# A change to a kernel

A Trainium2 kernel in Tile. Each change is traced through the code before it is run; then its result is given, and at the end why.

## The inputs

From the reference program:

~~~python
D_MODEL = 1024
BATCH = 1
SEQ = 256
DEPTH = 2
GLA_HEADS = 4
GLA_DK = 64
GLA_DV = 128
GLA_RANK = 16
GLA_TAU = 16.0
GLA_CHUNK = 64
DIFF_HEADS = 4
DIFF_DH = 64
DIFF_DV = 2 * DIFF_DH
Q_BLOCK = 128
A_QK = GLA_HEADS * GLA_DK
A_V = GLA_HEADS * GLA_DV
B_QK = DIFF_HEADS * 2 * DIFF_DH
B_V = DIFF_HEADS * DIFF_DV
EVEN_IN = 2 * A_QK + 2 * A_V + GLA_RANK + 2 * B_QK + B_V
EVEN_MIX = A_V + B_V
DIL_PATTERNS = ((128, 1), (512, 4), (2048, 16))
DIL_GROUPS = 3
DIL_HEADS = 4
DIL_DH = 128
ODD_IN = DIL_GROUPS * 3 * DIL_HEADS * DIL_DH
ODD_MIX = DIL_HEADS * DIL_DH
D_FF = 2816
CONV_W = 3
EPS = 1e-6
N_EVEN = (DEPTH + 1) // 2
N_ODD = DEPTH // 2
HEAD_DIM = 64
D_MIX = D_MODEL
DN_HEADS = 6
DN_WIDTH = DN_HEADS * HEAD_DIM
FX_HEADS = 6
FX_WIDTH = FX_HEADS * HEAD_DIM
POOL_GROUPS = 4
POOL_WIDTH = D_MIX - DN_WIDTH - FX_WIDTH
POOL_GROUP_DIM = POOL_WIDTH // POOL_GROUPS
POOL_WINDOWS = (2, 4, 8, 16)
CONV_WIDTH = 4
DN_CHUNK = 64
FX_BLOCK = 128
N_EXPERTS = 8
TOP_K = 2
def setup_inputs(seed=0):
    out = dict(first_inputs(seed))
    for name, value in second_inputs(seed + 1).items():
        if name != "x":
            out[name + "_2"] = value
    return out
def setup_inputs(seed=0):
    import zlib
    import numpy as np
    out = dict(_drawn_inputs(seed))
    spreads = {}
    factors = {'ev_gla_gain': 4.326,
     'ev_dq_gain': 3.449,
     'ev_dk_gain': 3.798,
     'ev_lq1': 3.946,
     'ev_lk1': 8.0,
     'ev_diff_gain': 3.469,
     'od_q_gain': 8.0,
     'od_k_gain': 8.0,
     'ffn_conv_b': 4.644,
     'dn_onorm_2': 4.983,
     'fx_qnorm_2': 7.998,
     'fx_knorm_2': 8.0,
     'ev_lk2': 3.254,
     'pool_scale_2': 4.501,
     'norm2_2': 3.708}
    for name, (base, spread) in spreads.items():
        noise = np.random.default_rng([zlib.crc32(name.encode()), seed]).standard_normal(out[name].shape)
        drawn = base * np.exp(spread * noise) if base else spread * noise
        out[name] = __import__('jax').numpy.asarray(drawn.astype(out[name].dtype))
    for name, factor in factors.items():
        out[name] = (out[name] * factor).astype(out[name].dtype)
    return out
~~~

## The kernel

This version passes the check below. Parts that the changes do not touch are left out, as marked.

~~~python
import numpy as np
import concourse.bass as bass
import concourse.tile as tile
from concourse import mybir
F32 = mybir.dt.float32
F32R = mybir.dt.float32r
BF16 = mybir.dt.bfloat16
I32 = mybir.dt.int32
AF = mybir.ActivationFunctionType
OP = mybir.AluOpType
AX = mybir.AxisListType.X
P = 128
S = 256
D = 1024
KT = D // P
DFF = 2816
FT = DFF // P
NE = 8
DE = 1536
EPS = 1e-6
NEG = -1e30
RAW_BUFS = 3
W_BUFS = 5
# ... lines 24 to 27 left out
MAN = {mybir.EngineType.PE}
TMP_BUFS = 3
MORE = {"mo": (0, 0), "f": (0, 4), "sw": (0, 4), "ev": (1, 1), "od": (1, 1)}
MP = 800
BK = 16
NB = P // BK
BLK = P * BK + BK
TH = P * P + P
# ... lines 36 to 42 stand in the diff
def rows_b(v):
    return np.repeat(v.reshape(1, -1), P, axis=0)
def units_cols(w, kper, c):
    k, n = w.shape
    kt = k // P
    a = w.reshape(kt // kper, kper, P, n // c, c).transpose(3, 0, 2, 1, 4)
    return np.ascontiguousarray(a).reshape(n // c * (kt // kper), P, kper * c)
# ... lines 50 to 54 left out
def tables(i):
    parts, out = [], {}
    def add(name, a, group):
        PRM[group, name] = (sum(p.shape[1] for p in parts), a.shape[1])
        parts.append(np.asarray(a, np.float32))
# ... lines 60 to 64 left out
    neg = lambda keep: np.where(keep, 0.0, NEG)
    two = lambda v: np.concatenate([v, v]).reshape(P, 1)
    tok = np.arange(S)
    add("ident", np.eye(P), "com")
# ... lines 69 to 96 left out
    qc, qb, kc, kb = (np.zeros((P, 6)) for _ in range(4))
# ... lines 98 to 111 left out
    for g, w in enumerate((2, 4, 8, 16)):
# ... lines 113 to 139 left out
    add("rtr", np.ascontiguousarray(i["router_2"][0].reshape(KT, P, NE).transpose(1, 0, 2)).reshape(P, -1), "mo")
    n = np.arange(NE)
    add("low8", rows_b(np.stack([n[None, :] < n[:, None]] * 2).astype(np.float32)), "mo")
    add("tri", np.concatenate([p < j, np.ones((P, P))], 1), "mo")
    add("slot", rows_b(np.arange(2 * CAP + P)), "mo")
    done("mo")
    return {"tab_" + k: v for k, v in out.items()}
HY = dict(dz=1152, da=1536, fq=1548, fk=1932, fv=2316, ff=2700, px=2706)
EV = dict(aq=0, ak=256, av=512, ag=1024, ar=1536, bq=1552, bk=2064, bv=2576)
def pack(i):
    gains = [i[n][l] for n, l in (("norm_mix", 0), ("norm_ffn", 0), ("norm_mix", 1), ("norm_ffn", 1), ("norm1_2", 0),
                                  ("norm2_2", 0), ("norm1_2", 1), ("norm2_2", 1))]
    a = {**tables(i), "gains": np.ascontiguousarray(np.stack([cols_t(g) for g in gains], 1)), "x": np.ascontiguousarray(i["x"].reshape(2, P, D))}
# ... lines 153 to 157 left out
    a["ev_o"] = units_cols(i["ev_w_out"][0], 2, D)
    for l in range(2):
        a[f"up{l}"] = units_cols(
            np.ascontiguousarray(i["ffn_w_up"][l].reshape(D, 2, FT, P).transpose(0, 2, 1, 3)).reshape(D, -1), 8, 256)
        a[f"dn{l}"] = units_cols(i["ffn_w_down"][l], 2, D)
    a["od_b"] = units_cols(i["od_w_in"][0], 4, 512)
    a["od_o"] = units_cols(i["od_w_out"][0], 2, D)
    for l in range(2):
        w = i["w_in_2"][l]
        small = np.zeros((D, P), np.float32)
# ... lines 168 to 173 left out
        a[f"hy_o{l}"] = units_cols(i["w_out_2"][l], 2, D)
    pair = lambda g, u, n: units_cols(
        np.ascontiguousarray(np.stack([g.reshape(D, n, P), u.reshape(D, n, P)], 2)).reshape(D, -1), 8, 256)
    a["fg_u"] = pair(i["ffn_gate_2"][0], i["ffn_up_2"][0], FT)
    a["fg_d"] = units_cols(i["ffn_down_2"][0], 2, D)
    g, u = (i[f"moe_{n}_2"][0] for n in ("gate", "up"))
    a["mo_h"] = np.concatenate([units_cols(np.ascontiguousarray(w[0, :, :512]), 4, 512) for w in (g, u)])
# ... lines 181 to 186 stand in the diff
    nc = tc.nc
    V, T, A, G = nc.vector, nc.tensor, nc.scalar, nc.gpsimd
    on = lambda s: stages is None or s in stages
    from contextlib import ExitStack
    from functools import partial
    with ExitStack() as es:
        pool = lambda name, **k: es.enter_context(tc.tile_pool(name=name, bufs=1, **k))
# ... lines 194 to 196 left out
        def ps(tag="sm", dt=F32):
            return pp.tile([P, 512], dt, tag=tag, name=tag, bufs=4)
# ... lines 199 to 204 left out
        def pr(name, lo=0, n=None):
            g = "com" if ("com", name) in PRM else tabs["now"]
            o, w = PRM[g, name]
            return tabs[g][:, o + lo : o + (w if n is None else lo + n)]
        x = cp.tile([P, 2, D], F32, name="x")
        nc.sync.dma_start(x[:, 0], a["x"][0])
        gains = cp.tile([P, 8, KT], F32, name="gains")
        nc.scalar.dma_start(gains, a["gains"])
        table_load(cp, "com")
        ident = pr("ident")
# ... lines 215 to 217 left out
        V.tensor_copy(identb, ident)
# ... lines 219 to 221 left out
        def after(inst, prev):
            if prev is not None:
                tc.add_manual_dep(
                    inst.ins, prev.name,
                    mybir.DependencyInfo(mybir.DependencyClass.NoSync, mybir.DependencyReason.DATA),
                    reason="order of the activation tables")
# ... lines 228 to 233 left out
        def wbuf(tag, n, dt, bufs):
            sp, extra, at = more_bufs.get(tag, (None, 0, 0))
            more_bufs[tag] = (sp, extra, (at + 1) % (bufs + extra))
            if at < bufs:
                return wp.tile([P, n], dt, tag=tag, name=tag, bufs=bufs)
            return sp.tile([P, n], dt, tag=tag, name=tag, bufs=extra)
        def more_weights(sp, raw, w):
            for tag, n in (("raw", raw), ("wh", w), ("wl", w)):
                more_bufs[tag] = (sp, n, 0)
        def wload(src, k, c):
            n = k * c
            raw = wbuf("raw", 2048, F32, RAW_BUFS)
            nc.sync.dma_start(raw[:, :n], src)
            w = []
            for i in range(0, n, n // 2):
                wh, wl = wbuf("wh", 1024, F32R, W_BUFS), wbuf("wl", 1024, F32R, W_BUFS)
                r, h, m = raw[:, i : i + n // 2], wh[:, : n // 2], wl[:, : n // 2]
                A.copy(h, r)
# ... lines 252 to 255 left out
        def mm3(o, lh, ll, rh, rl, first, last):
# ... lines 257 to 259 left out
        def split(oh, ol, src):
            A.copy(oh, src)
            V.tensor_sub(ol, src, oh.bitcast(F32))
# ... lines 263 to 284 left out
        def norm_turn(t, tag):
# ... lines 286 to 290 left out
            for n in range(2):
                p = ps(tag)
                for k in range(4):
                    kk = 4 * n + k
# ... lines 295 to 298 left out
        def proj_steps(src, u, hT, c=512):
            o = [ps("pj") for _ in range(2)]
            for hf in range(2):
                w = wload(src[u + hf], 4, c)
                for t in range(2):
                    s = slice(t * P, (t + 1) * P)
                    for k in range(4):
                        kk = hf * 4 + k
# ... lines 307 to 334 left out
        def head_pairs(src, tag):
# ... lines 336 to 338 left out
            for t in range(2):
                ts_ = slice(t * P, (t + 1) * P)
                for f in range(2):
                    q = o[f][:, t * S : (t + 1) * S]
                    for k in range(KT):
                        for i, (j, v) in enumerate(((0, 0), (0, 1), (1, 0))):
                            T.matmul(q, hT[j][:, k, ts_], w[f][k][v], start=t + k + i == 0, stop=k == KT - 1 and i == 2,
                                     skip_group_check=True)
# ... lines 347 to 351 left out
            p = ps("pj")
# ... lines 353 to 356 left out
        def ending(rows, acc, tag, more, head, late=False):
# ... lines 358 to 370 left out
        class Out:
            def __init__(self, src, units, m, more):
                self.src, self.units, self.m, self.more = src, units, m, more
                self.acc = None
                self.w = []
            def begin(self):
                if self.acc is None:
                    self.acc = [[ps("pj") for _ in range(2)] for _ in range(2)]
# ... lines 379 to 399 left out
        def group_rstd(sp, p, g, n, name, mean=True, i=0):
# ... lines 401 to 407 left out
        def grp(ap, g):
            return ap.rearrange("p (g n) -> p g n", g=g)
# ... lines 410 to 417 left out
        def rest(*gens):
            for g in gens:
                for _ in g:
                    pass
# ... lines 422 to 525 left out
                        po[t] = ps("pj")
# ... lines 527 to 550 left out
                at = sp.tile([P, 4, P], F32, name="at")
# ... lines 552 to 555 left out
                    p = ps("pj")
# ... lines 557 to 562 left out
                        p = ps("pj")
# ... lines 564 to 586 left out
                            p = ps("pj")
# ... lines 588 to 596 left out
                            p = ps("pj")
# ... lines 598 to 685 left out
                def up(f):
                    w = wload(a[f"up{l}"][f], 8, 256)
                    p = ps("pj")
                    for g in range(2):
                        proj_feat(p[:, g * S : (g + 1) * S], w, g, hT)
                    return p
# ... lines 692 to 801 left out
        def hybrid(l, more, head, next_head):
            hT = nrm["h"]
            with ExitStack() as s_:
# ... lines 805 to 815 left out
                    p = ps("pj")
# ... lines 817 to 876 left out
                    mult = sp.tile([P, 2], F32, name="mult")
# ... lines 878 to 971 left out
                    back = scratch.tile([12 * NB * BK * BK], F32, name="back", tag="back")
# ... lines 973 to 1004 left out
                def inverse(t, g):
                    if t:
                        lev = xp.tile([P, 1536], F32, tag=("xTh", "xTl")[g], name="lev", bufs=2)
                        at = {"U": 0, "Am": 384, "Tt": 768, "Q": 1152}
# ... lines 1009 to 1024 left out
                    for s in (16, 32):
                        Tt, Q = lt("Tt"), lt("Q")
                        pt, pq = ps(), ps()
                        for i in range(3):
                            T.matmul(pq[:, i * P : (i + 1) * P], Am[:, i], U[:, i], start=i == 0, stop=True,
                                     skip_group_check=True)
# ... lines 1031 to 1036 left out
                        for i in range(3):
                            T.matmul(pu[:, i * P : (i + 1) * P], Tt[:, i], Q[:, i], start=i == 0, stop=True,
                                     skip_group_check=True)
# ... lines 1040 to 1051 left out
                    for i in range(3):
                        T.matmul(pz[:, i * n : (i + 1) * n], AT[:, i], Y[:, i, :n], start=i == 0, stop=True,
                                 skip_group_check=True)
# ... lines 1055 to 1057 left out
                    for i in range(3):
                        T.matmul(pu[:, i * n : (i + 1) * n], U[:, i], Z[:, i, :n], start=i == 0, stop=True,
                                 skip_group_check=True)
# ... lines 1061 to 1067 left out
                def side_pool():
                    for f in range(2):
# ... lines 1070 to 1075 left out
                        for k in range(2 * f + 2):
                            nx = sp.tile([P, 16 + S], F32, tag="tmp", name="nx", bufs=TMP_BUFS)
                            sh = 1 << k
                            lo = slice(64, P) if k == 2 * f + 1 else slice(0, P)
# ... lines 1080 to 1084 left out
                        y = sp.tile([P, S], F32, tag="py", name="y", bufs=2)
# ... lines 1086 to 1092 left out
                    p = ps("pj")
# ... lines 1094 to 1112 left out
                            p = ps("pj")
# ... lines 1114 to 1126 left out
                        po = ps("pj")
                        for h0 in range(0, 6, 2):
                            s = ps("pj")
# ... lines 1130 to 1144 left out
                            pt = ps("pj")
# ... lines 1146 to 1161 left out
                k0 = chain(keys(0, 0), keys(0, 1), values(0), values(1))
                k1 = chain(keys(1, 0), keys(1, 1))
# ... lines 1164 to 1176 left out
                def state():
# ... lines 1178 to 1184 left out
                    for e in range(2):
                        A.copy(st[half(e), e:6:2], b6(pk[half(e), :384])[:, e::2])
                    V.tensor_copy(wT, grp(pw_[:, :384], 3))
                    yield
                    pv = ps()
                    for f in range(3):
                        T.matmul(pv[:, f * P : (f + 1) * P], wT[:, f], flat(st[:, 2 * f : 2 * f + 2]), start=f == 0,
                                 stop=True, skip_group_check=True)
                    V.tensor_sub(u1, uw1[:, 0], b6(pv[:, :384]))
                    yield
                def dn_out(t):
# ... lines 1196 to 1198 left out
                    for h in range(6):
                        q = po[:, h * 64 : (h + 1) * 64]
                        T.matmul(q, qkT[:, t, h], vn[:, h], start=h == 0, stop=t == 0, skip_group_check=True)
                        if t:
                            T.matmul(q, qd[:, h // 2], st[:, h], start=False, stop=True, skip_group_check=True)
# ... lines 1204 to 1211 left out
                    for f in range(3):
                        T.transpose(p[:, f * P : (f + 1) * P], od[:, f * P : (f + 1) * P], ident)
                    split(mh[:, 0:3, ts_], ml[:, 0:3, ts_], grp(p[:, :384], 3))
                    yield
                out_ = Out(a[f"hy_o{l}"], (2, 3, 1, 0), (mh, ml), more)
                body = out_.body()
                weave([chain(state(), dn_out(1)), dn_out(0)], [body])
                rest(body)
                rest(out_.first_tile())
                return out_.second_tile(next_head)
        def swiglu(more, head, next_head):
            hT = nrm["h"]
            with tc.tile_pool(name="swi", bufs=1) as sp:
                more_weights(sp, *MORE["sw"])
                acc = [[ps() for _ in range(2)] for _ in range(2)]
                def one(f):
                    w = wload(a["fg_u"][f], 8, 256)
                    p = ps("pj")
# ... lines 1230 to 1232 left out
                def mid(f, p):
                    u = sp.tile([P, S], F32, tag="u", name="u", bufs=3)
                    si = A.activation(u, p[:, :S], AF.Silu)
# ... lines 1236 to 1239 left out
                    split(ph[:, 0], pl[:, 0], u)
                    return ph, pl
                return up_down(one, mid, a["fg_d"], acc, more, sp, head, next_head)
        def moe(more, head, next_head):
            hT = nrm["h"]
            with tc.tile_pool(name="moe", bufs=1) as sp:
                table_load(sp, "mo")
                more_weights(sp, *MORE["mo"])
                xh = xp.tile([P, 2, D], F32R, tag="xTh", name="xh", bufs=2)
                xl = xp.tile([P, 2, D], F32R, tag="xTl", name="xl", bufs=2)
                for t in range(2):
                    split_gain([(xh[:, t], xl[:, t], x[:, t], nrm["r", t])])
                slots = pr("slot")
                pos = sp.tile([P, 2, NE], F32, name="pos")
                gates = sp.tile([P, 2, NE], F32, name="gates")
                sel = sp.tile([P, 2, NE], F32, name="sel")
# ... lines 1256 to 1261 stand in the diff
                rl = sp.tile([P, KT, NE], F32R, name="rl")
                split(rh, rl, grp(pr("rtr"), KT))
                def router():
                    p = ps()
                    for k in range(KT):
                        mm3(p[:NE, :S], rh[:, k], rl[:, k], hT[0][:, k], hT[1][:, k], k == 0, k == KT - 1)
                    lgT = sp.tile([NE, S], F32, name="lgT")
                    V.tensor_copy(lgT, p[:NE, :S])
                    yield
                    p = ps()
                    for t in range(2):
                        T.transpose(p[:, t * NE : (t + 1) * NE], lgT[:, t * P : (t + 1) * P], ident[:NE, :NE])
                    V.tensor_copy(lg, grp(p[:, : 2 * NE], 2))
                    sq = lambda name: sp.tile([P, 2, NE, NE], F32, tag="sq8", name=name, bufs=2)
                    d, r = sq("d"), sq("r")
                    V.tensor_tensor(d, lg.unsqueeze(2).to_broadcast([P, 2, NE, NE]),
                                    lg.unsqueeze(3).to_broadcast([P, 2, NE, NE]), op=OP.subtract)
                    low = pr("low8").rearrange("p (t i j) -> p t i j", t=2, i=NE)
                    V.scalar_tensor_tensor(r, d, 0.0, low, op0=OP.is_ge, op1=OP.mult)
                    V.scalar_tensor_tensor(r, d, 0.0, r, op0=OP.is_gt, op1=OP.max)
                    rank = sp.tile([P, 2, NE], F32, name="rank")
                    V.reduce_sum(rank, r, axis=AX)
                    V.tensor_scalar(selb, rank, 2.0, None, op0=OP.is_lt)
                    yield
                    p = ps()
                    T.matmul(p[:, :NE], trib[:, 0], selb[:, 0], start=True, stop=True, skip_group_check=True)
                    for t in range(2):
                        T.matmul(p[:, NE : 2 * NE], trib[:, 1 - t], selb[:, t], start=False, stop=t == 1,
                                 skip_group_check=True)
                    for t in range(2):
                        T.matmul(p[:, 2 * NE : 3 * NE], trib[:, 1], selb[:, t], start=False, stop=t == 1,
                                 skip_group_check=True)
                    V.tensor_scalar(sel, rank, 2.0, None, op0=OP.is_lt)
                    V.tensor_copy(pos, grp(p[:, : 2 * NE], 2))
# ... lines 1296 to 1301 stand in the diff
                    col = [sp.tile([P, 2], F32, name=f"col{i}") for i in range(2)]
                    V.reduce_max(col[0], lg, axis=AX)
                    V.tensor_sub(pb, lg, bc(col[0], NE))
                    A.activation(pb, pb, AF.Exp)
                    V.reduce_sum(col[1], pb, axis=AX)
                    V.reciprocal(col[1], col[1])
                    V.tensor_mul(pb, pb, bc(col[1], NE))
                    V.tensor_mul(pb, pb, sel)
                    V.reduce_sum(col[0], pb, axis=AX)
                    V.reciprocal(col[0], col[0])
                    V.tensor_mul(gates, pb, bc(col[0], NE))
                def first_up(mid):
                    o = {}
                    o[0, 0], o[0, 1] = yield from head
                    w = [wload(a["mo_h"][2 + half], 4, 512) for half in range(2)]
                    for t in range(2):
                        o[1, t] = ps("pj")
                        ts_ = slice(t * P, (t + 1) * P)
                        for half in range(2):
                            for k in range(4):
                                kk = half * 4 + k
                                mm3(o[1, t], hT[0][:, kk, ts_], hT[1][:, kk, ts_], *w[half][k], kk == 0, kk == KT - 1)
                            yield
                    uh = sp.tile([P, 2, 512], F32R, tag="yh", name="uh", bufs=1)
                    ul = sp.tile([P, 2, 512], F32R, tag="yl", name="ul", bufs=1)
                    for t in range(2):
                        u = sp.tile([P, 512], F32, tag="u", name="u", bufs=3)
                        last_silu[0] = A.activation(u, o[0, t], AF.Silu).ins
# ... lines 1330 to 1503 stand in the diff
                 partial(head_rows, a["hy_b1"], 0, 384), partial(head_rows, a["mo_h"], 0, 512), None]
        todo = [i for i in range(len(steps)) if on(i)]
        nrm["at"] = todo[0]
        norm_scale(0)
        norm_turn(0, "sm")
        head = heads[todo[0]]("pj")
        next(head)
# ... lines 1511 to 1519 left out
def kernel(**inputs):
    import concourse.bacc as bacc
    from concourse.bass_utils import run_bass_kernel_spmd
    arrays = pack({k: np.asarray(v) for k, v in inputs.items()})
    nc = bacc.Bacc("TRN2", target_bir_lowering=False, num_devices=1)
    aps = {n: nc.dram_tensor(f"in_{n}", v.shape, mybir.dt.from_np(v.dtype), kind="ExternalInput").ap()
           for n, v in arrays.items()}
    out = nc.dram_tensor("out_x", (2, P, D), F32, kind="ExternalOutput").ap()
    with tile.TileContext(nc, schedule_with_timeline_sim=True) as tc:
        build(tc, aps, out)
    r = run_bass_kernel_spmd(nc, [{f"in_{n}": v for n, v in arrays.items()}], core_ids=[0])
    return r.results[0]["out_x"].reshape(1, S, D)
~~~

## The check

Each version is built for the chip and then run in the instruction-level simulator with its race detector on. The run must end, and the outputs must be finite and agree with the reference within bounds. A version can fail by a data race, a semaphore race, a deadlock, NaN or inf, wrong values, a read of memory that it has not written, or a refusal by the build. The simulator fills memory that was never written with NaN and refuses most reads of bytes that still belong to an earlier tile. Tile gives a tile its slot at its first write; tiles of one tag take their slots in the order in which the code first writes them, while other ready work may be reordered; a deadlock over slots is found when the kernel is built. The race detector takes semaphore waits and drains, with what follows from them, as order. Queue order serves between TensorE's matmuls and transposes, except in the row-tile case below; on another engine it does not order a compute instruction's write after an earlier compute instruction's read, whatever the distance. It also counts as data races, when nothing orders them, two engines on one PSUM bank and 32-partition quadrant, reads included; two matmuls from different row tiles of one tiling mode into one bank and quadrant; and two Pool instructions in which different Q7 cores both read or both write the same 16 partitions, the cores being counted from each operand's start partition. A wait on an engine's compute instruction covers its earlier compute instructions. Most reads of SBUF or PSUM bytes last written under another tensor's name are refused, padding included.

## Change 1, to the kernel above

~~~diff
--- before.py
+++ after.py
@@ -36,7 +36,8 @@
 C32 = 32
 NT = 3
 CAP = C32 * NT
-MW_BUFS = 8
+UP_SLOTS = 9
+DN_SLOTS = 16
 Q = D // 4
 def cols_t(v):
     return np.ascontiguousarray(v.reshape(-1, P).T)
@@ -181,6 +182,43 @@
     a["mo_u"] = np.ascontiguousarray(np.stack([g, u], 1).reshape(NE, 2, KT, P, DE).transpose(0, 2, 1, 3, 4)).reshape(-1, P, DE)
     a["mo_d"] = np.ascontiguousarray(i["moe_down_2"][0]).reshape(-1, P, D)
     return a
+class Hand:
+    def __init__(self):
+        self.ops, self.count, self.wrote, self.read = [], {}, {}, {}
+    def op(self, eng, go, reads=(), writes=(), load=None):
+        waits = {}
+        def need(at):
+            if at[0] != eng:
+                waits[at[0]] = max(waits.get(at[0], 0), at[1])
+        for r in reads:
+            if r in self.wrote:
+                need(self.wrote[r])
+        for w in writes:
+            for at in self.read.get(w) or ([self.wrote[w]] if w in self.wrote else []):
+                need(at)
+        lane, n = (load, 16) if load else (eng, 1)
+        self.count[lane] = self.count.get(lane, 0) + n
+        at = (lane, self.count[lane])
+        for r in reads:
+            self.read.setdefault(r, []).append(at)
+        for w in writes:
+            self.wrote[w], self.read[w] = at, []
+        self.ops.append((eng, waits, go, lane, n))
+    def emit(self, nc, engines, last):
+        sems = {lane: nc.alloc_semaphore("hand" + "".join(str(c) for c in lane if c not in " (),'")) if isinstance(lane, str)
+                else nc.alloc_semaphore("hand_" + "_".join(map(str, lane))) for lane in self.count}
+        for name, e in engines:
+            seen = {}
+            for eng, waits, go, lane, n in self.ops:
+                if eng == name:
+                    for w, v in waits.items():
+                        if v > seen.get(w, 0):
+                            e.wait_ge(sems[w], v)
+                            seen[w] = v
+                    go().then_inc(sems[lane], n)
+            if name == "SP":
+                for lane in last:
+                    e.wait_ge(sems[lane], self.count[lane])
 class Ctx:
     pass
 def build(tc, a, out, stages=None):
@@ -1256,6 +1294,7 @@
                 selb = sp.tile([P, 2, NE], BF16, name="selb")
                 lg = sp.tile([P, 2, NE], F32, name="lg")
                 mosti = sp.tile([P, 1], I32, name="mosti")
+                manyi = sp.tile([P, NE], I32, name="manyi")
                 trib = sp.tile([P, 2, P], BF16, name="trib")
                 V.tensor_copy(trib, grp(pr("tri"), 2))
                 rh = sp.tile([P, KT, NE], F32R, name="rh")
@@ -1296,6 +1335,7 @@
                     most = sp.tile([P, 1], F32, name="most")
                     V.reduce_max(most, p[:, 2 * NE : 3 * NE], axis=AX)
                     V.tensor_copy(mosti, most)
+                    V.tensor_copy(manyi, p[:, 2 * NE : 3 * NE])
                     yield
                 def shares():
                     pb = sp.tile([P, 2, NE], F32, name="pb")
@@ -1330,174 +1370,264 @@
                         V.tensor_mul(u, u, o[1, t])
                         split(uh[:, t], ul[:, t], u)
                     mid[0] = (uh, ul)
-                banks = {}
-                def bank(kind):
-                    b, at = banks[kind]
-                    banks[kind] = (b, (at + 1) % len(b))
-                    return b[at]
-                def experts(base, mid):
-                    oh = sp.tile([P, 2, NE, P], F32R, tag="oh", name="oh")
-                    def places(e):
-                        for t in range(2):
-                            V.tensor_scalar(oh[:, t, e], slots[:, base : base + P], pos[:, t, e : e + 1],
-                                            sel[:, t, e : e + 1], op0=OP.is_equal, op1=OP.mult)
-                    first = (0, 3, NE - 3)
-                    for e in range(3):
-                        places(e)
-                    made, turned, back = {}, {}, {}
-                    def gather(e):
+                first = (0, 3, NE - 3)
+                nk = DE // P
+                H = 2 * Q
+                oh = sp.tile([P, 2, NE, P], F32R, name="oh")
+                uTs = [sp.tile([P, nk, CAP], F32, name=f"uT{i}") for i in range(2)]
+                ohTs = [sp.tile([P, 2, P], F32R, name=f"ohT{i}") for i in range(2)]
+                y = sp.tile([P, D], F32, name="y")
+                class Experts:
+                    def __init__(self, base, mid, op):
+                        self.base, self.mid, self.op, self.many = base, mid, op, None
+                        self.at = {"up": 0, "dn": 0, "us": 0, "u": 0, "d": 0}
+                        self.made, self.where = {}, {}
+                        self.order, self.busy = [("u", 0, j) for j in range(UP_SLOTS)], set()
+                    def more(self):
+                        d, u = [("d", 0, j) for j in range(nk)], [("u", 0, j) for j in range(UP_SLOTS, 2 * KT)]
+                        self.order, d = self.order + d[:4], d[4:]
+                        while u or d:
+                            self.order += u[:1] + d[:1]
+                            u, d = u[1:], d[1:]
+                        for e in range(1, NE):
+                            self.order += [("u", e, j) for j in range(2 * KT)]
+                            if e > 1:
+                                self.order += [("d", e - 1, j) for j in range(nk)]
+                        self.order += [("d", NE - 1, j) for j in range(nk)]
+                        self.feed()
+                    def ring(self, name, n):
+                        i = self.at[name]
+                        self.at[name] = (i + 1) % n
+                        return i
+                    def bank(self, kind):
+                        return ("up", self.ring("up", 6)) if kind == "up" else ("dn", self.ring("dn", 2))
+                    def feed(self):
+                        while self.order:
+                            kind, e, j = self.order[0]
+                            slot = (kind, self.at[kind])
+                            if slot in self.busy:
+                                return
+                            self.order.pop(0)
+                            self.ring(kind, UP_SLOTS if kind == "u" else DN_SLOTS)
+                            self.busy.add(slot)
+                            self.where[kind, e, j] = slot
+                            if kind == "u":
+                                lo = 512 if e in self.mid else 0
+                                dst, src = ups[slot[1]][:, : 2 * (DE - lo) // 2], a["mo_u"][e * KT * 2 + j][:, lo:]
+                            else:
+                                dst, src = dns[slot[1]], a["mo_d"][e * nk + j]
+                            self.op("SP", lambda dst=dst, src=src: nc.sync.dma_start(dst, src), (), [slot], load=slot)
+                    def used(self, slots):
+                        self.busy -= set(slots)
+                        self.feed()
+                    def third(self, e, go):
+                        if self.many is None:
+                            return go()
+                        with T.If(self.many[e] > 2 * C32):
+                            go()
+                    def places(self):
+                        for e in range(NE):
+                            for t in range(2):
+                                V.tensor_scalar(oh[:, t, e], slots[:, self.base : self.base + P], pos[:, t, e : e + 1],
+                                                sel[:, t, e : e + 1], op0=OP.is_equal, op1=OP.mult)
+                    def gather(self, e):
                         for k0 in range(0, KT, 2):
                             for k in (k0, k0 + 1):
-                                p = bank("up")[:, : 3 * CAP]
-                                for n, (t, part) in enumerate((t, part) for t in range(2) for part in (xh, xl)):
-                                    T.matmul(p, part[:, t, k * P : (k + 1) * P], oh[:, t, e : e + 3, :CAP], start=n == 0, stop=n == 3)
+                                b = self.bank("up")
+                                p = banks[b][:, : 3 * CAP]
+                                def go(k=k, p=p):
+                                    for n, (t, part) in enumerate((t, part) for t in range(2) for part in (xh, xl)):
+                                        i = T.matmul(p, part[:, t, k * P : (k + 1) * P], oh[:, t, e : e + 3, :CAP], start=n == 0, stop=n == 3)
+                                    return i
+                                self.op("PE", go, (), [b])
                                 o, g = xg[k // 4][:, k % 4], nrm["g"][:, k : k + 1]
-                                A.activation(o, grp(p, 3), AF.Copy, scale=g) if k % 2 else V.tensor_scalar_mul(o, grp(p, 3), g)
+                                if k % 2:
+                                    self.op("ACT", lambda o=o, p=p, g=g: A.activation(o, grp(p, 3), AF.Copy, scale=g), [b], [("xg", k)])
+                                else:
+                                    self.op("DVE", lambda o=o, p=p, g=g: V.tensor_scalar_mul(o, grp(p, 3), g), [b], [("xg", k)])
                             yield
-                    def product(o, l, w, first, last):
-                        T.matmul(o, l, w, start=first, stop=last, skip_group_check=True)
-                    def up(e):
-                        lo = 512 if e in mid else 0
-                        n = (DE - lo) // 4
-                        o = [[bank("up") for _ in range(2)] for _ in range(NT)]
+                    def up(self, e):
+                        n = (DE - (512 if e in self.mid else 0)) // 4
+                        o = [[self.bank("up") for _ in range(2)] for _ in range(NT)]
                         for k in range(KT):
-                            for m in range(2):
-                                w = sp.tile([P, DE], F32, tag="mw", name="mw", bufs=MW_BUFS)
-                                nc.sync.dma_start(w[:, : 4 * n], a["mo_u"][(e * KT + k) * 2 + m][:, lo:])
-                                for t in range(NT):
+                            w = [self.where[("u", e, 2 * k + m)] for m in range(2)]
+                            def tiles(ts, k=k, w=w):
+                                for m in range(2):
+                                    for t in ts:
+                                        for g in range(4):
+                                            i = T.matmul(banks[o[t][m]][g * C32 : (g + 1) * C32, :n],
+                                                         xg[k // 4][:, k % 4, e - first[e // 3], t * C32 : (t + 1) * C32],
+                                                         ups[w[m][1]][:, g * n : (g + 1) * n], start=k == 0, stop=k == KT - 1,
+                                                         skip_group_check=True)
+                                return i
+                            def go(k=k, tiles=tiles):
+                                if k == 0:
+                                    return tiles(range(NT))
+                                self.third(e, lambda: tiles((2,)))
+                                return tiles((0, 1))
+                            self.op("PE", go, [*w, ("xg", k)], [b for bs in o for b in bs])
+                            self.used(w)
+                            yield
+                        self.made[e] = []
+                        for t in range(NT):
+                            i = self.ring("us", 3)
+                            u, gate, lin = us[i][:, :n], banks[o[t][0]][:, :n], banks[o[t][1]][:, :n]
+                            self.op("ACT", lambda u=u, p=gate: A.activation(u, p, AF.Silu), [o[t][0]], [("us", i)])
+                            self.op("DVE", lambda u=u, p=lin: V.tensor_mul(u, u, p), [o[t][1], ("us", i)], [("us", i)])
+                            self.made[e].append(i)
+                    def turn(self, e):
+                        uT = uTs[e % 2]
+                        k1 = 0
+                        if e in self.mid:
+                            k1 = 4
+                            u = self.mid[e]
+                            for k0 in (0, 2):
+                                b = self.bank("up")
+                                p = banks[b]
+                                def go(k0=k0, p=p, u=u):
+                                    for k in (k0, k0 + 1):
+                                        n = 0
+                                        for t in range(2):
+                                            for part in u:
+                                                i = T.matmul(p[:, (k - k0) * S : (k - k0 + 1) * S], part[:, t, k * P : (k + 1) * P],
+                                                             oh[:, t, :2], start=k == k0 and n == 0, stop=n == 3,
+                                                             skip_group_check=True)
+                                                n += 1
+                                    return i
+                                self.op("PE", go, ["yh", "yl"], [b])
+                                self.op("ACT", lambda k0=k0, p=p: A.copy(uT[:, k0 : k0 + 2], grp(p, 2)[:, :, :CAP]), [b], [("uT", e % 2)])
+                        c = (nk - k1) // 4
+                        for t, i in enumerate(self.made.pop(e)):
+                            b = self.bank("up")
+                            p, u = banks[b], us[i]
+                            def go(p=p, u=u):
+                                for i in range(c):
+                                    j = T.transpose(p[:, i * P : (i + 1) * P], u[:, i * P : (i + 1) * P], ident)
+                                return j
+                            self.op("PE", go, [("us", i)], [b])
+                            self.op("ACT", lambda p=p, t=t: A.copy(uT[:, k1:, t * C32 : (t + 1) * C32].rearrange("p (g c) n -> p c g n", c=c),
+                                                                  p[:, : c * P].rearrange("p (c g n) -> p c g n", c=c, g=4)), [b], [("uT", e % 2)])
+                        b = self.bank("up")
+                        p = banks[b]
+                        def go():
+                            for t in range(2):
+                                i = T.transpose(p[:CAP, t * P : (t + 1) * P], oh[:, t, e, :CAP].bitcast(F32), ident)
+                            return i
+                        self.op("PE", go, (), [b])
+                        self.op("ACT", lambda: A.copy(ohTs[e % 2][:CAP], p[:CAP, :S].rearrange("p (t n) -> p t n", t=2)), [b], [("ohT", e % 2)])
+                    def down(self, e):
+                        uT = uTs[e % 2]
+                        b0, b1 = self.bank("dn"), self.bank("dn")
+                        for k0 in range(0, nk, 2):
+                            w = [self.where[("d", e, k0 + i)] for i in range(2)]
+                            def halves(k0=k0, w=w):
+                                for i in range(2):
                                     for g in range(4):
-                                        product(o[t][m][g * C32 : (g + 1) * C32, :n], xg[k // 4][:, k % 4, e - first[e // 3], t * C32 : (t + 1) * C32],
-                                                w[:, g * n : (g + 1) * n], k == 0, k == KT - 1)
+                                        t, c = g % 2, g // 2 * H
+                                        j = T.matmul(banks[b0][g * C32 : (g + 1) * C32], uT[:, k0 + i, t * C32 : (t + 1) * C32],
+                                                     dns[w[i][1]][:, c : c + H], start=k0 + i == 0, stop=k0 + i == nk - 1, skip_group_check=True)
+                                return j
+                            def quarters(k0=k0, w=w):
+                                for i in range(2):
+                                    for g in range(4):
+                                        T.matmul(banks[b1][g * C32 : (g + 1) * C32, :Q], uT[:, k0 + i, 2 * C32 :],
+                                                 dns[w[i][1]][:, g * Q : (g + 1) * Q], start=k0 + i == 0, stop=k0 + i == nk - 1, skip_group_check=True)
+                            def go(k0=k0, halves=halves, quarters=quarters):
+                                self.third(e, quarters) if k0 else quarters()
+                                return halves()
+                            self.op("PE", go, [*w, ("uT", e % 2)], [b0, b1])
+                            self.used(w)
                             yield
-                        made[e] = []
-                        for t in range(NT):
-                            u = sp.tile([P, 384], F32, tag="u", name="u", bufs=3)
-                            A.activation(u[:, :n], o[t][0][:, :n], AF.Silu)
-                            V.tensor_mul(u[:, :n], u[:, :n], o[t][1][:, :n])
-                            made[e].append(u)
-                    def turn(e):
-                        uT = sp.tile([P, DE // P, CAP], F32, tag="uT", name="uT", bufs=2)
-                        turned[e] = uT
-                        k1 = 0
-                        if e in mid:
-                            k1 = 4
-                            u = mid[e]
-                            for k0 in (0, 2):
-                                p = bank("up")
-                                for k in (k0, k0 + 1):
-                                    n = 0
-                                    for t in range(2):
-                                        for part in u:
-                                            T.matmul(p[:, (k - k0) * S : (k - k0 + 1) * S], part[:, t, k * P : (k + 1) * P],
-                                                     oh[:, t, :2], start=k == k0 and n == 0, stop=n == 3,
-                                                     skip_group_check=True)
-                                            n += 1
-                                A.copy(uT[:, k0 : k0 + 2], grp(p, 2)[:, :, :CAP])
-                        c = (DE // P - k1) // 4
-                        for t, u in enumerate(made.pop(e)):
-                            p = bank("up")
-                            for i in range(c):
-                                T.transpose(p[:, i * P : (i + 1) * P], u[:, i * P : (i + 1) * P], ident)
-                            A.copy(uT[:, k1:, t * C32 : (t + 1) * C32].rearrange("p (g c) n -> p c g n", c=c),
-                                   p[:, : c * P].rearrange("p (c g n) -> p c g n", c=c, g=4))
-                        p = bank("up")
-                        for t in range(2):
-                            T.transpose(p[:CAP, t * P : (t + 1) * P], oh[:, t, e, :CAP].bitcast(F32), ident)
-                        ohT = sp.tile([P, 2, P], F32R, tag="ohT", name="ohT", bufs=2)
-                        A.copy(ohT[:CAP], p[:CAP, :S].rearrange("p (t n) -> p t n", t=2))
-                        back[e] = ohT
-                    def down(e):
-                        uT = turned.pop(e)
-                        acc = [bank("dn"), bank("dn")]
-                        nk = DE // P
-                        H = 2 * Q
-                        w = []
-                        for kk in range(nk):
-                            if kk % 4 == 0:
-                                raw = wbuf("raw", 2 * D, F32, RAW_BUFS)
-                                nc.sync.dma_start(grp(raw, 2), a["mo_d"][e * nk + kk : e * nk + kk + 2].rearrange("k p c -> p k c"))
-                                w += [raw[:, :D], raw[:, D:]]
-                            elif kk % 4 >= 2:
-                                one = wbuf(("wh", "wl")[kk % 2], D, F32, W_BUFS)
-                                nc.sync.dma_start(one, a["mo_d"][e * nk + kk])
-                                w.append(one)
-                            for g in range(4):
-                                t, c = g % 2, g // 2 * H
-                                product(acc[0][g * C32 : (g + 1) * C32], uT[:, kk, t * C32 : (t + 1) * C32],
-                                        w[kk][:, c : c + H], kk == 0, kk == nk - 1)
-                            for g in range(4):
-                                product(acc[1][g * C32 : (g + 1) * C32, :Q], uT[:, kk, 2 * C32 :], w[kk][:, g * Q : (g + 1) * Q],
-                                        kk == 0, kk == nk - 1)
-                            if kk % 2:
-                                yield
-                        yh = sp.tile([P, D], F32R, tag="yh", name="yh", bufs=1)
-                        yl = sp.tile([P, D], F32R, tag="yl", name="yl", bufs=1)
-                        y = sp.tile([P, D], F32, tag="y", name="y", bufs=1)
-                        A.copy(y[: 2 * C32, :H], acc[0][: 2 * C32])
-                        V.tensor_copy(y[: 2 * C32, H:], acc[0][2 * C32 :])
-                        for g in range(4):
-                            o, p = y[2 * C32 : CAP, g * Q : (g + 1) * Q], acc[1][g * C32 : (g + 1) * C32, :Q]
-                            V.tensor_copy(o, p) if g % 2 else A.copy(o, p)
-                        split(yh[:CAP], yl[:CAP], y[:CAP])
-                        back[e] = (back[e], yh, yl)
-                    def scatter(e, kind="dn"):
-                        ohT, yh, yl = back.pop(e)
+                        for eng, o, p, b in [("ACT", y[: 2 * C32, :H], banks[b0][: 2 * C32], b0), ("DVE", y[: 2 * C32, H:], banks[b0][2 * C32 :], b0)] + [
+                                (("ACT", "DVE")[g % 2], y[2 * C32 : CAP, g * Q : (g + 1) * Q], banks[b1][g * C32 : (g + 1) * C32, :Q], b1)
+                                for g in range(4)]:
+                            self.op(eng, lambda f=A.copy if eng == "ACT" else V.tensor_copy, o=o, p=p: f(o, p), [b], ["y" + eng])
+                        self.op("ACT", lambda: A.copy(yh[:CAP], y[:CAP]), ["yACT", "yDVE"], ["yh"])
+                        self.op("DVE", lambda: V.tensor_sub(yl[:CAP], y[:CAP], yh[:CAP].bitcast(F32)), ["yACT", "yDVE", "yh"], ["yl"])
+                    def scatter(self, e, kind="dn"):
                         for n in range(2):
                             for t in range(2):
                                 c = slice(n * 512, (n + 1) * 512)
-                                p = bank(kind)
-                                T.matmul(p, ohT[:CAP, t], yh[:CAP, c], start=True, stop=False)
-                                T.matmul(p, ohT[:CAP, t], yl[:CAP, c], start=False, stop=True)
-                                V.scalar_tensor_tensor(x[:, t, c], p, gates[:, t, e : e + 1], x[:, t, c],
-                                                       op0=OP.mult, op1=OP.add)
+                                b = self.bank(kind)
+                                p = banks[b]
+                                def go(c=c, t=t, p=p):
+                                    T.matmul(p, ohTs[e % 2][:CAP, t], yh[:CAP, c], start=True, stop=False)
+                                    return T.matmul(p, ohTs[e % 2][:CAP, t], yl[:CAP, c], start=False, stop=True)
+                                self.op("PE", go, [("ohT", e % 2), "yh", "yl"], [b])
+                                self.op("DVE", lambda c=c, t=t, p=p: V.scalar_tensor_tensor(x[:, t, c], p, gates[:, t, e : e + 1], x[:, t, c],
+                                                                                            op0=OP.mult, op1=OP.add), [b], [("x", t, n)])
                                 if e == NE - 1:
-                                    (nc.sync, nc.scalar)[t].dma_start(out[t][:, c], x[:, t, c])
+                                    self.op(("SP", "ACT")[t], lambda c=c, t=t: (nc.sync, nc.scalar)[t].dma_start(out[t][:, c], x[:, t, c]),
+                                            [("x", t, n)], [("out", t, n)], load=("out", t, n))
                                 yield
-                    rest(gather(0))
-                    for e in range(3, NE):
-                        places(e)
-                    for e in range(NE):
-                        side = scatter(e - 2) if e >= 2 else iter(())
-                        for k, _ in enumerate(up(e)):
-                            if k % 2 == 1:
-                                next(side, 0)
-                                next(side, 0)
-                        more_ = gather(first[(e + 1) // 3]) if e % 3 == 2 else iter(())
-                        if e:
-                            for k, _ in enumerate(down(e - 1)):
-                                next(more_, 0)
-                                if k == 3:
-                                    turn(e)
-                        else:
-                            turn(e)
-                    last = down(NE - 1)
-                    next(last)
-                    rest(scatter(NE - 2, "up"))
-                    rest(last)
-                    rest(scatter(NE - 1, "up"))
+                    def run(self):
+                        for e in range(NE):
+                            side = self.scatter(e - 2) if e >= 2 else iter(())
+                            for k, _ in enumerate(self.up(e)):
+                                if k % 2 == 1:
+                                    next(side, 0)
+                                    next(side, 0)
+                            more_ = self.gather(first[(e + 1) // 3]) if e % 3 == 2 else iter(())
+                            if e:
+                                for k, _ in enumerate(self.down(e - 1)):
+                                    next(more_, 0)
+                                    if k == 3:
+                                        self.turn(e)
+                            else:
+                                self.turn(e)
+                        last = self.down(NE - 1)
+                        next(last)
+                        rest(self.scatter(NE - 2, "up"))
+                        rest(last)
+                        rest(self.scatter(NE - 1, "up"))
+                def at_once(eng, go, reads=(), writes=(), load=None):
+                    go()
                 mid = {}
+                ups = [sp.tile([P, DE], F32, name=f"up{i}") for i in range(UP_SLOTS)]
                 with tc.manual_schedule(engines=MAN):
-                    first, route = first_up(mid), router()
-                    next(first)
+                    first_, route = first_up(mid), router()
+                    next(first_)
                     next(route)
-                    next(first)
+                    next(first_)
                     next(route)
-                    next(first)
+                    next(first_)
                     next(route)
                     shares()
-                    rest(first)
-                banks["up"] = ([ps("pj") for _ in range(4)] + [ps() for _ in range(2)], 0)
-                banks["dn"] = ([ps() for _ in range(2)], 0)
+                    rest(first_)
+                us = [sp.tile([P, 512], F32, tag="u", name="u", bufs=3) for _ in range(3)]
+                yh, yl = (t.rearrange("p t c -> p (t c)") for t in mid[0])
+                dns = [wbuf(tag, D, F32, W_BUFS) for _ in range(W_BUFS) for tag in ("wh", "wl")]
+                for _ in range(RAW_BUFS):
+                    raw = wbuf("raw", 2 * D, F32, RAW_BUFS)
+                    dns += [raw[:, :D], raw[:, D:]]
+                banks = {("up", i): ps("pj") if i < 4 else ps() for i in range(6)}
+                banks.update({("dn", i): ps() for i in range(2)})
                 xg = [xp.tile([P, KT // 2, 3, CAP], F32, tag=tag, name="xg", bufs=2) for tag in ("xTh", "xTl")]
+                main = Experts(0, mid, at_once)
                 with tc.manual_schedule(engines=MAN):
-                    experts(0, mid)
+                    main.places()
+                    main.feed()
+                    rest(main.gather(0))
+                main.many = [nc.values_load(manyi[:1, e : e + 1], engines=[mybir.EngineType.PE], min_val=0, max_val=S) for e in range(NE)]
+                hand = Hand()
+                main.op = hand.op
+                main.more()
+                main.run()
+                with tc.tile_critical():
+                    hand.emit(nc, (("SP", nc.sync), ("ACT", A), ("DVE", V), ("PE", T)), [("out", t, n) for t in range(2) for n in range(2)])
                 full = nc.values_load(mosti[:1, :1], min_val=0, max_val=S)
+                def over(base):
+                    with tc.manual_schedule(engines=MAN):
+                        e = Experts(base, {}, at_once)
+                        e.places()
+                        e.feed()
+                        rest(e.gather(0))
+                        e.more()
+                        e.run()
                 with tc.If(full > CAP):
-                    with tc.manual_schedule(engines=MAN):
-                        experts(CAP, {})
+                    over(CAP)
                     with tc.If(full > 2 * CAP):
-                        with tc.manual_schedule(engines=MAN):
-                            experts(2 * CAP, {})
+                        over(2 * CAP)
         steps = [even, partial(ffn, 0), odd, partial(ffn, 1), partial(hybrid, 0), swiglu, partial(hybrid, 1), moe]
         heads = [partial(head_rows, a["ev_b"], 8, 512), partial(head_pairs, a["up0"]), partial(head_rows, a["od_b"], 0, 512),
                  partial(head_pairs, a["up1"]), partial(head_rows, a["hy_b0"], 0, 384), partial(head_pairs, a["fg_u"]),
~~~

### Trace

1. Hunks in order.
- Constants: `MW_BUFS` goes; `UP_SLOTS = 9` and `DN_SLOTS = 16` come.
- `Hand`: records ops with read and write names, counts one lane per engine (+1) and per load slot (+16), and emits `wait_ge` and `then_inc` by hand.
- `manyi` [128, 8] I32 is declared, then written by DVE from `p[:, 16:24]`.
- `experts` becomes `Experts`. `oh`, `uTs`, `ohTs`, `y`, `ups`, `us`, `dns` are fixed tiles; `yh`, `yl` alias `mid[0]`; eight PSUM banks stay as six "up" and two "dn". `third` puts tile 2 under `T.If`. The main pass runs in `tc.tile_critical()`; overflow passes use `at_once`.

2. `manyi`. `V.tensor_copy(manyi, p[...])` has one PSUM input, on DVE, after the matmuls that write columns 16 to 24. Tile tracks it. All 128 partitions are written before `values_load(manyi[:1, e:e+1])`. Closed.

3. Slots. `dns` has 5×2 + 3×2 = 16 entries, equal to `DN_SLOTS`. With `MORE["mo"] = (0, 0)`, `wbuf` wraps at `bufs`, so five "wh", five "wl" and three "raw" tiles are live, exactly the slot counts. `us` takes the three "u" slots after the two `first_up` tiles are read. SBUF grows by one 6 KiB weight slot and the 32 bytes of `manyi`; the total cannot be formed from the printed lines.

4. The feed ring. `main.feed()` under `at_once` loads u(0,0..8) into slots 0 to 8. `more()` orders d0..d3, then u9, d4, u10, d5 and so on. d0..d3 take d slots 0 to 3; u9 stops on busy slot 0. After k=0, `used` frees slots 0, 1: u9, d4, u10, d5 load. k=1 frees 2, 3: u11, u12. k=3 frees 6, 7: u15, d10, d11, then u(1,0) into slot 7. Each `where` entry is set before k=4..7 needs it. For e=2, d(1,0..3) take d slots 12 to 15 and d(1,4) waits for `down(0)` to free slot 0; u(3,0) sits behind them and is needed only after `down(1)`. The ring never looks up a missing key.

5. Load semaphores. A reload of slot ("u",0) writes a name whose `read` list holds the PE op, so SP waits on the PE lane. A PE op waits for the slot lane at its full multiple of 16. One semaphore serves one slot, and only one DMA is in flight on it. Lanes: 3 engines + 9 + 16 + 4 out = 32. The nine loads before the section are ordered by Tile. No semaphore race arises here.

6. What `need` leaves out. The line `if at[0] != eng` drops every dependency whose last access was on the same engine. Every wait is therefore cross-engine. The question for ACT and DVE is whether each same-engine hazard is covered by a chain through another engine. Two further narrowings matter: a write with a non-empty `read` list waits only on the readers, and PE ops list banks only as writes.

7. Banks. In `up(0)` the ring stands at 8 mod 6 = 2, so `o` takes banks 2, 3, 4, 5, 0, 1. Silu on ACT reads `o[t][0]`, DVE reads `o[t][1]`: different banks. The transposes in `turn` write a bank whose readers are waited for. Partitions 32g..32g+32 are column tiles of one row tile. These close on `need`.

8. `us[i]`. ACT writes it, DVE waits for ACT, then reads and writes it in place; PE waits for DVE. The next Silu write waits for the PE read, which followed DVE. Chain complete.

9. `uT`. Several `A.copy` ops write ("uT", e % 2) with no wait between them, but into disjoint regions: blocks 0:2, 2:4, then columns t×32 of blocks k1 onward. The first write of expert e+2 waits for the PE reads of `down(e)`; later ACT copies follow it on the same sequencer. PE waits for the last ACT count, which covers earlier ones.

10. Evacuation in `down`, bank b0. ACT reads partitions 0:64, DVE 64:128: different quadrants. For b1, ACT takes g = 0, 2 and DVE g = 1, 3, again different quadrants. No bank conflict.

11. `A.copy(yh[:CAP], y[:CAP])`, reads ["yACT", "yDVE"]. `wrote["yDVE"]` gives a wait on the DVE lane. `wrote["yACT"]` is ("ACT", n) and is dropped. The three ACT copies into `y` are at `y[:64, :512]`, `y[64:96, 0:256]` and `y[64:96, 512:768]`. Does the DVE wait cover them? The DVE copies read [b0] or [b1] and write "yDVE". In `down(0)`, `read["yDVE"]` and `wrote["yDVE"]` are empty, so they wait only on PE. Nothing on DVE has waited for those ACT copies. The copy into `yh` thus reads bytes that ACT wrote one and more instructions earlier, the g=2 copy directly before it, with no semaphore between. The Trainium skill, "VectorE: DVE Perf Modes", states that a same-engine read after write is unsafe without a semaphore and that the vendor compiler treats it as needing one. The check grants queue order only to TensorE. In the passing version Tile placed this wait inside `split`; the hand version loses it. This is a read after write that nothing orders, met at expert 0.

12. `V.tensor_sub(yl, y, yh)` reads "yDVE" with the wait dropped, but it waits for "yh" on ACT, and that copy waited for the last DVE write of `y`. Covered. The next round's DVE write of `y` follows this DVE read; the chain runs `tensor_sub`, PE scatter (reads "yl"), later PE matmuls of `down`, wait on b0. For e ≥ 1, scatter(e−1) is issued in `up(e+1)` before `down(e)`, so it holds. At the tail, `next(last)` then scatter(6) precede the evacuation.

13. `x[:, t, c]` is updated in place by DVE once per expert with no declared read. Between scatter(e) and scatter(e+1), PE rewrites the same "dn" banks and waits for the earlier DVE reads, and DVE waits for PE. A chain exists.

14. `third`. For k = 0 all tiles run with `start`, so banks of tile 2 are always written. When the count is at most 64, the `oh` columns 64:96 are zero and the partial result is zero. The increment sits on the last unconditional matmul; the Trainium skill, "TensorE: Matmul & The Clock Gate", states that matmuls complete in program order. In `over`, `many` is None, so no branch is built under Tile. Whether the builder accepts `T.If` inside the critical section cannot be read from the printed lines.

15. Exit. SP waits for the four out lanes at 16 each, including the two issued from ACT.

16. Weighing. No printed line makes the build refuse, and the rings and counts close without a cycle. The fault of step 11 is present on every schedule, since the wait is never emitted, and is reached in `down(0)`. The forecast is a data race on `y` between ACT's evacuation copies and its copy into `yh`.

Verdict before the run: it fails with a data race (chance of passing: 20 in 100).

### Result

The version failed with a data race.

~~~text
RaceCondition: Single-core race (core 0)
READ(y_12145) without proper synchronization with prior op WRITE(y_12145) which is Activation instruction #1161, but this READ is only synchronized with Activation instructions through #1156.
Prior Instruction I-12820 : ACT TensorCopy wait:S[handPE]>=32 out=[dt.float32@y_12145_set:[[1024, 64], [1, 512]]] in=[dt.float32@sm_12350_set:[[512, 64], [1, 512]]]  update:S[handACT]++1
Current Instruction I-12824 : ACT TensorCopy wait:S[handDVE]>=9 out=[dt.float32r@uh_12315_set:[[1024, 96], [1, 1024]]] in=[dt.float32@y_12145_set:[[1024, 96], [1, 1024]]]  update:S[handACT]++1
~~~

## Trying a fix

Step 11 found this: I-12820 is the b0 copy, ACT #1161, into `y[:64, :512]`; I-12824 copies `y` into `yh`. Its only printed wait, handDVE>=9, carries ACT order to #1156. `need` must keep same-engine waits everywhere except on TensorE, covering reads, writes and `x` updates alike.

~~~diff
--- before.py
+++ after.py
@@ -189,5 +189,5 @@
         waits = {}
         def need(at):
-            if at[0] != eng:
+            if at[0] != eng or eng != "PE":
                 waits[at[0]] = max(waits.get(at[0], 0), at[1])
         for r in reads:
~~~

The copy into `yh` now also waits on handACT for the last "yACT" write, which covers the earlier two. Each added wait names a count already reached by earlier instructions of its own queue, so no cycle arises, and no semaphore or tile is added. PE keeps queue order. What remains is a fault later in the hand section, perhaps around `T.If` or the overflow passes, that the first race hid. Chance of passing: 77 in 100.

The patched version passed the check.

The run confirms that own-lane waits close the race, and the check meets no further fault in the patched version, which was not run on a chip. "covering reads, writes and `x` updates alike" asks too much: the waits before the patch already order `x`, through step 13's chain and, from `scatter(6)` to `scatter(7)`, through the "yl" wait. The patch cures the fault but over-orders: disjoint ScalarE copies, such as those into `uT` and `y`, now wait on one another; the change itself stays whole.

## Why change 1 failed

The rule comes from the message and the check: a read must be synchronized with the earlier write, even on one engine, TensorE apart. Before the change, Tile's semaphore protected `split(yh[:CAP], yl[:CAP], y[:CAP])`.

Chip harm is unsettled. The skill page that step 11 names measured one intervening DVE op as enough; the detector gives distance no credit. The reported pair has two copies between; the g = 2 copy has none.

The trace in hindsight. Step 11 decided it; the reported writer is the first of its three copies.

Step 4: "d(1,4) waits for `down(0)` to free slot 0" is false. The d(1) loads follow u(2,15), fed at k = 3 of `up(2)`, after `down(0)`; all twelve find free slots.

Step 13: "PE rewrites the same "dn" banks" fails between `scatter(6)` and `scatter(7)`, which both use "up". Order still holds there, through the "yl" wait; from `scatter(5)` to `scatter(6)` the bank waits of `down(6)` are the chain that the step names.

The first result settles the doubts of steps 3 and 14: the space sufficed and `T.If` was built. The trace named no second fault, and the patched version's pass shows none.

To carry over. When Tile-scheduled code moves into `tc.tile_critical()` with hand-made waits, list each ScalarE, VectorE or GpSimd access to bytes that the same engine accessed earlier, where at least one of the two is a write. Each needs a wait on that engine's own semaphore, a drain, or a chain through another engine that waited for the earlier access.
